# A change to a kernel

A Trainium2 kernel in raw Bass. Each change is traced through the code before it is run; then its result is given, and at the end why.

## The inputs

From the reference program:

~~~python
D_MODEL = 2048
BATCH = 1
SEQ = 256
DEPTH = 1
DEC_BATCH = 8
DEC_SEQ = 8
PAST_LEN = 2048
PAGE_SIZE = 128
HEAD_DIM = 128
CONV_WIDTH = (D_MODEL * 3) // 8
POOL_WIDTH = D_MODEL // 4
CHUNK_WIDTH = D_MODEL - CONV_WIDTH - POOL_WIDTH
CONV_K = 3
CHUNK = 128
N_CHUNK_HEADS = CHUNK_WIDTH // HEAD_DIM
POOL_WINDOWS = (2, 4, 8, 16)
N_POOL_GROUPS = len(POOL_WINDOWS)
POOL_GROUP_DIM = POOL_WIDTH // N_POOL_GROUPS
POOL_BUF = max(POOL_WINDOWS) - 1
IN_WIDTH = 3 * CONV_WIDTH + 2 * CHUNK_WIDTH + POOL_WIDTH
N_EXPERT_GROUPS = 4
EXPERTS_PER_GROUP = 4
N_EXPERTS = N_EXPERT_GROUPS * EXPERTS_PER_GROUP
TOP_K_EXPERT = 2
D_EXPERT = D_MODEL // 4
ALPHA = (2 * DEPTH) ** 0.25
BETA = (8 * DEPTH) ** -0.25
LN_EPS = 1e-5
kernel_name = "hybrid_conv_chunkmlp_pool_hmoe_step"
_drawn_inputs = setup_inputs
def setup_inputs(seed: int = 0) -> dict:
    key = jax.random.key(seed)
    ks = jax.random.split(key, 26)
    f = jnp.float32
    nrm = lambda k, s: jax.random.normal(k, s, f)
    return {
        "x_prompt": nrm(ks[0], (BATCH, SEQ, D_MODEL)),
        "x_sample": nrm(ks[1], (DEC_BATCH, DEC_SEQ, D_MODEL)),
        "state_conv": nrm(ks[2], (DEPTH, DEC_BATCH, CONV_K - 1, CONV_WIDTH)),
        "state_pool": nrm(ks[3], (DEPTH, DEC_BATCH, POOL_BUF, POOL_WIDTH)),
        "w_in": nrm(ks[4], (DEPTH, D_MODEL, IN_WIDTH)) * D_MODEL ** -0.5,
        "conv_w": nrm(ks[5], (DEPTH, CONV_K, CONV_WIDTH)) * CONV_K ** -0.5,
        "sgu_ln_g": 1.0 + 0.1 * nrm(ks[6], (DEPTH, CHUNK_WIDTH)),
        "sgu_ln_b": 0.01 * nrm(ks[7], (DEPTH, CHUNK_WIDTH)),
        "sgu_w": nrm(ks[8], (DEPTH, N_CHUNK_HEADS, CHUNK, CHUNK)) * CHUNK ** -0.5,
        "sgu_b": 1.0 + 0.1 * nrm(ks[9], (DEPTH, N_CHUNK_HEADS, CHUNK)),
        "pool_w": nrm(ks[10], (DEPTH, N_POOL_GROUPS, POOL_GROUP_DIM, POOL_GROUP_DIM)) * POOL_GROUP_DIM ** -0.5,
        "pool_scale": 1.0 + 0.1 * nrm(ks[11], (DEPTH, POOL_WIDTH)),
        "w_out": nrm(ks[12], (DEPTH, D_MODEL, D_MODEL)) * (D_MODEL ** -0.5 * BETA),
        "ln1_g": 1.0 + 0.1 * nrm(ks[13], (DEPTH, D_MODEL)),
        "ln1_b": 0.01 * nrm(ks[14], (DEPTH, D_MODEL)),
        "router_group_w": nrm(ks[15], (DEPTH, D_MODEL, N_EXPERT_GROUPS)) * D_MODEL ** -0.5,
        "router_group_b": 0.01 * nrm(ks[16], (DEPTH, N_EXPERT_GROUPS)),
        "router_expert_w": nrm(ks[17], (DEPTH, D_MODEL, N_EXPERTS)) * D_MODEL ** -0.5,
        "router_expert_b": 0.01 * nrm(ks[18], (DEPTH, N_EXPERTS)),
        "expert_w_gate": nrm(ks[19], (DEPTH, N_EXPERTS, D_MODEL, D_EXPERT)) * D_MODEL ** -0.5,
        "expert_w_up": nrm(ks[20], (DEPTH, N_EXPERTS, D_MODEL, D_EXPERT)) * D_MODEL ** -0.5,
        "expert_w_down": nrm(ks[21], (DEPTH, N_EXPERTS, D_EXPERT, D_MODEL)) * (D_EXPERT ** -0.5 * BETA),
        "ln2_g": 1.0 + 0.1 * nrm(ks[22], (DEPTH, D_MODEL)),
        "ln2_b": 0.01 * nrm(ks[23], (DEPTH, D_MODEL)),
    }
def setup_inputs(seed=0):
    import zlib
    import numpy as np
    out = dict(_drawn_inputs(seed))
    spreads = {}
    factors = {'sgu_ln_b': 5.804,
     'ln1_b': 3.563,
     'router_group_b': 8.0,
     'router_expert_b': 14.886,
     'ln2_b': 5.779}
    for name, (base, spread) in spreads.items():
        noise = np.random.default_rng([zlib.crc32(name.encode()), seed]).standard_normal(out[name].shape)
        drawn = base * np.exp(spread * noise) if base else spread * noise
        out[name] = __import__('jax').numpy.asarray(drawn.astype(out[name].dtype))
    for name, factor in factors.items():
        out[name] = (out[name] * factor).astype(out[name].dtype)
    return out
~~~

## The kernel

This version passes the check below. Parts that the changes do not touch are left out, as marked.

~~~python
import concourse.bass as bass
from concourse import mybir
FP32 = mybir.dt.float32
F32R = mybir.dt.float32r
INT32 = mybir.dt.int32
ALU = mybir.AluOpType
ACT = mybir.ActivationFunctionType
AXX = mybir.AxisListType.X
P = 128
ALPHA = 2 ** 0.25
EPS = 1e-5
class Tally:
    def __init__(self, sem):
        self.sem, self.value, self.base, self.per = sem, 0, 0, None
    def inc(self, instruction):
        instruction.then_inc(self.sem, 1)
        self.value = self.value + 1
        self.base += 1
        return self.value
    def enter(self, turn, per):
        self.start, self.per = self.base, per
        self.value = self.base + turn * per
    def leave(self, turns):
        assert self.base - self.start == self.per, (self.base - self.start, self.per)
        self.base = self.value = self.start + self.per * turns
def hybrid_trunk_kernel(nc, x_prompt, x_sample, state_conv, state_pool, w_in, conv_w, sgu_ln_g,
# ... lines 27 to 30 left out
    D = x_prompt.shape[2]
    SEQ = x_prompt.shape[1]
    NB, NT = x_sample.shape[0:2]
    NTOK = SEQ + NB * NT
    TILES = [(0, P), (P, P), (SEQ, NTOK - SEQ)]
    KT = D // P
    CONV = state_conv.shape[3]
    POOL = state_pool.shape[3]
    CHW = D - CONV - POOL
    CT, HT, PT = CONV // P, CHW // P, POOL // P
    PBUF = state_pool.shape[2]
    WINDOWS = (2, 4, 8, 16)
    NG, NE = rg_w.shape[2], re_w.shape[2]
    EG = NE // NG
    F = w_gate.shape[3]
    FT = F // P
    GW = 2 * P
    CK = 8
    CH = CK * GW
    RING = 3
    G_P, G_V, G_U, G_H, G_C, G_B, G_O = 0, 2, 5, 8, 11, 14, 17
    G_END = G_O + D // GW
    CHUNKS1 = 2 * G_END
# ... lines 54 to 59 left out
    USE = {name: n for n, name in enumerate(uses)}
    USE_O = len(uses)
    USE_R = USE_O + 2 * (G_END - G_O)
    uses = ["bias"] + [f"r{i}{q}" for i in range(3) for q in range(4)] + ["lgT", "lg", "pos"]
    USE.update({name: USE_R + n for n, name in enumerate(uses)})
    USE_E = USE_R + len(uses)
    C = 80
    ROUNDS = -(-NTOK // C)
    STEPS = ROUNDS * NE
    ECH = 12
    LEAD = 6
    BIG = 4096.0
    KB = 1024
    base = (nc.sbuf_base + 63) // 64 * 64
    def at(name, offset, shape, dt=FP32):
        return nc.alloc_sbuf_tensor_at(name, shape, dt, offset=base + offset, align_bytes=4)
    RAW0 = 0
    RING_HI = RAW0 + 6 * 8 * KB
    RING_LO = RING_HI + 24 * KB
    TOK0 = RING_LO + 24 * KB
    XA = TOK0 + 24 * KB
    XT_B = KT * NTOK * 4
    YT_HI0, YT_LO0 = XA + 2 * XT_B, XA + 3 * XT_B
    MISC = XA + 4 * XT_B
    raw = [at(f"raw{s}", RAW0 + s * 8 * KB, [P, CH]) for s in range(6)]
    w_hi = [at(f"w_hi{s}", RING_HI + s * 8 * KB, [P, CH], F32R) for s in range(RING)]
    w_lo = [at(f"w_lo{s}", RING_LO + s * 8 * KB, [P, CH], F32R) for s in range(RING)]
    tok = at("tok", TOK0, [P, 3, D])
    brow = at("brow", TOK0, [P, 3, D])[64:65, 2, 0:HT * P].rearrange("p (h c) -> p h c", h=HT)
    xT_hi = at("xT_hi", XA, [P, KT, NTOK], F32R)
    xT_lo = at("xT_lo", XA + XT_B, [P, KT, NTOK], F32R)
    yT_hi = at("yT_hi", YT_HI0, [P, KT, NTOK], F32R)
    yT_lo = at("yT_lo", YT_LO0, [P, KT, NTOK], F32R)
    ROW = NTOK * 4
    T0 = RAW0 + 24 * KB
    ZW = 2 + SEQ + NB * (2 + NT)
    PW = PBUF + SEQ + NB * (PBUF + NT)
    zext = at("zext", T0, [P, CT, ZW])
# ... lines 98 to 122 left out
    par_nat = at("par_nat", PX1 + CT * (2 * NB + 2 + 2 * NB) * 4, [3 * CT + PT, P])
    lng = at("lng", XA, [P, D])
    lnb = at("lnb", XA + 8 * KB, [P, D])
    mixT = [at(f"mixT{s}", XA + 16 * KB + s * 2 * ROW, [P, 2, NTOK]) for s in range(3)]
    tmp = at("tmp", MISC, [P, PT, NTOK])
    CO = MISC + PT * ROW
    ident = at("ident", CO, [P, P])
    before = at("before", CO + 512, [P, P])
# ... lines 131 to 134 left out
    vstats = at("vstats", CO + 2208, [P, 3, 2, 6])
    vmv = at("vmv", CO + 2352, [P, 3, 2])
    vstd = at("vstd", CO + 2376, [P, 3])
    vrstd = at("vrstd", CO + 2388, [P, 3])
    rcount_i = at("rcount_i", CO + 2400, [P, 16], INT32)
    slots_i = at("slots_i", CO + 1536, [P, P], INT32)
    xstats = at("xstats", MISC, [P, 3, 8, 6])
    rg_nat = at("rg_nat", XA + 24064, [P, KT, NG])
    re_nat = at("re_nat", XA + 24320, [P, KT, NE])
    rw = at("rw", XA + 25344, [P, KT, NG + NE])
    rbias = at("rbias", XA + 26624, [1, NG + NE])
    x1T = at("x1T", XA + 26720, [P, KT, NTOK])
    rbias_all = at("rbias_all", XA + 48384, [1, NG + NE])
    yout = at("yout", XA + 16 * KB, [P, D])
    onehot = at("onehot", XA + 47232, [P, 3, C])
    xg = at("xg", XA + 48 * KB, [P, D])
    xgT_hi = at("xgT_hi", XA + 56 * KB, [P, KT, C], F32R)
    xgT_lo = at("xgT_lo", XA + 64 * KB, [P, KT, C], F32R)
    aT_hi = at("aT_hi", XA + 72 * KB, [P, FT, C], F32R)
    aT_lo = at("aT_lo", XA + 74 * KB, [P, FT, C], F32R)
    silu = at("silu", XA + 76 * KB, [P, F])
    a_sb = at("a_sb", XA + 78 * KB, [P, F])
    lgT = at("lgT", XA + 78 * KB, [NG + NE, 3 * P])
    yrows = [at(f"yrows{i}", RAW0 + 16 * KB * i, [P, 2, D]) for i in range(3)]
    small = [MISC + 576]
    def little(name, shape, dt=FP32):
        n = 4
        for d in shape[1:]:
            n *= d
        t = at(name, small[0], shape, dt)
        small[0] += n
        assert small[0] <= CO
        return t
    logits = little("logits", [P, 3, NG + NE])
    rank = little("rank", [P, 3, STEPS])
    facts = little("facts", [P, 3, NE, 3])
    token_i = little("token_i", [P, 2, 3], INT32)
    token = little("token", [P, 2, 3])
    earlier = little("earlier", [P, 4, 4])
    LG = NG + 1
    most_of = little("most_of", [P, 3 * LG])
    expd = little("expd", [P, 3, NG + NE])
    beaten = at("beaten", XA + 16 * KB, [P, 3 * LG, 4, 8])
    place_in = little("place_in", [P, 3, NG + NE])
    group_of = little("group_of", [P, 3, NG])
    mask = little("mask", [P, 3, NE])
    second = little("second", [P, 3, NE])
    gsum = little("gsum", [P, 3])
    esum = little("esum", [P, 3])
    gb_nat = little("gb_nat", [P, 2, KT])
    norm_bias = little("norm_bias", [P, 3])
    count_max = little("count_max", [P, 1])
    gather_row = little("gather_row", [P, 1], INT32)
    result_rows = little("result_rows", [P, STEPS], INT32)
    result_row = little("result_row", [P, 1], INT32)
    gates = little("gates", [P, STEPS])
    fullest = little("fullest", [P, 2], INT32)
    ps = nc.alloc_psum_tensor("ps", [P, 8, 512], FP32)
    S = nc.alloc_semaphore
    act_step = S("act_step")
    raw_full = [S(f"raw_full{s}") for s in range(6)]
    hi_ready, lo_ready = S("hi_ready"), S("lo_ready")
    w_used = S("w_used")
    x_in = [S(f"x_in{i}") for i in range(3)]
    pool_const = S("pool_const")
    par_in = S("par_in")
    sgu_in = S("sgu_in")
    state_in = S("state_in")
    tb_full = [S(f"tb_full{b}") for b in range(2)]
    tb_free = [S(f"tb_free{b}") for b in range(2)]
    xhi_ready = S("xhi_ready")
    pair_free = [S(f"pair_free{k}") for k in range(3)]
    dve_step = S("dve_step")
# ... lines 208 to 212 left out
    copy_out = S("copy_out")
    sp_turns, pool_turns = S("sp_turns"), S("pool_turns")
    rw_in = S("rw_in")
    gb_nat_in = S("gb_nat_in")
# ... lines 217 to 223 left out
    lgT_pad, lgT_ready, logits_ready = S("lgT_pad"), S("lgT_ready"), S("logits_ready")
# ... lines 225 to 230 left out
    gathered, scattered = S("gathered"), S("scattered")
# ... lines 232 to 238 left out
    ln2_in = S("ln2_in")
# ... lines 240 to 243 left out
    fin_ready = [S(f"fin_ready{i}") for i in range(3)]
    y_out = S("y_out")
    x1_dram = nc.dram_tensor("x1_rows", (NTOK, D), FP32).ap()
    y_dram = nc.dram_tensor("result_rows_dram", (2 * NTOK, D), FP32).ap()
    def tb(n):
        return n % 2, n // 2 + 1
    def wait_read(eng, *names):
        for name in names:
            b, full = tb(USE[name])
            eng.wait_ge(tb_free[b], full)
    def wait_group_read(eng, g):
        eng.wait_ge(pair_free[g % 3], g // 3 + 1)
    win_v = w_in[0].rearrange("(p t) n -> p t n", t=KT)
    wout_v = w_out[0].rearrange("(j p) n -> p j n", p=P)
    COL_P, COL_V = 3 * CONV + 2 * CHW, 3 * CONV + CHW
    x_tiles = [x_prompt[0, 0:P, :], x_prompt[0, P:SEQ, :], x_sample.rearrange("b t d -> (b t) d")]
    HALF_O = (1, 0)
    def wait_alone(eng, sem, value, turns):
        eng.wait_ge(sem, value)
        eng.sem_inc(turns, 1)
    def small_inputs(sp):
# ... lines 265 to 274 left out
        for b in range(NB):
            sp.dma_start(wsb_nat[NT * b:NT * (b + 1), :, NT * b:NT * (b + 1)],
                          sgu_w[0][:, 0:NT, 0:NT].rearrange("h t s -> t h s")).then_inc(sgu_in, 16)
        sp.dma_start(sg_g[:, :], sgu_ln_g[0:1, :].to_broadcast([P, CHW])).then_inc(gb_in, 16)
        sp.dma_start(sg_b[:, :], sgu_ln_b[0:1, :].to_broadcast([P, CHW])).then_inc(gb_in, 16)
        sp.dma_start(new_pool_sample[0][:, 0:PBUF - NT, :], state_pool[0][:, NT:PBUF, :])\
           .then_inc(copy_out, 16)
    def sp_program(sp):
        def load_x(i):
            m = TILES[i][1]
            sp.dma_start(tok[0:m, i, :], x_tiles[i]).then_inc(x_in[i], 16)
        load_x(0)
        load_x(1)
        for c in range(4):
# ... lines 289 to 292 left out
            if c >= RING:
                sp.wait_ge(lo_ready, c - RING + 1)
            g, h = c // 2, c % 2
            sp.dma_start(raw[c % 3][:, :].rearrange("p (t n) -> p t n", t=CK),
                         win_v[:, CK * h:CK * h + CK, COL_P + GW * g:COL_P + GW * (g + 1)])\
              .then_inc(raw_full[c % 3], 16)
        with sp.Fori(0, 5) as s:
            for i in range(6):
                c = 2 * G_V + 6 * s + i
                wait_alone(sp, lo_ready, c - RING + 1, sp_turns)
                k = (2 * G_V + i) % 3
                col = COL_V - CONV * s + GW * (i // 2)
                sp.dma_start(raw[k][:, :].rearrange("p (t n) -> p t n", t=CK),
                             win_v[:, CK * (i % 2):CK * (i % 2) + CK, bass.ds(col, GW)])\
                  .then_inc(raw_full[k], 16)
        def out_chunk(c, k, h, col):
            wait_alone(sp, lo_ready, c - RING + 1, sp_turns)
            sp.dma_start(raw[k][:, :].rearrange("p (t n) -> p t n", t=CK),
                         wout_v[:, CK * h:CK * h + CK, col]).then_inc(raw_full[k], 16)
        with sp.Fori(0, 2) as s:
            for i in range(6):
# ... lines 314 to 338 left out
    def group_products(pe, g, acts, halves, turn=0, turns_at=0, wait_half=None):
# ... lines 340 to 343 left out
        for n in range(2):
            if n and wait_half:
                pe.wait_ge(*wait_half)
            k = (2 * g + n) % 3
            pe.wait_ge(lo_ready, 2 * g + n + 1 + turn * (2 * turns_at))
            wh = w_hi[k][:, :].rearrange("p (t n) -> p t n", t=CK)
            wl = w_lo[k][:, :].rearrange("p (t n) -> p t n", t=CK)
# ... lines 351 to 360 left out
    def pe_mixer(pe):
        def bank_of(n, add=0):
            b, full = tb(n)
            if n >= 2:
                pe.wait_ge(tb_free[b], full - 1 + add)
            return b, ps[:, TB0 + b, :]
        pe.wait_ge(pool_const, 6)
# ... lines 368 to 375 left out
        X, Y = (xT_hi, xT_lo), (yT_hi, yT_lo)
# ... lines 377 to 481 left out
    def split_hi(act, c, turn=0, per=0):
        k = c % 3
        act.wait_ge(raw_full[k], 16 * (c // 3 + 1) + turn * (16 * per // 3))
        if c >= RING:
            act.wait_ge(w_used, c - RING + 1 + turn * per)
        act.activation(w_hi[k][:, :], raw[k][:, :], ACT.Copy).then_inc(hi_ready, 1)
    def split_lo(dve, c, turn=0, per=0):
        k = c % 3
        dve.wait_ge(hi_ready, c + 1 + turn * per)
        dve.tensor_tensor(w_lo[k][:, :], raw[k][:, :], w_hi[k][:, :].bitcast(FP32), ALU.subtract)\
           .then_inc(lo_ready, 1)
    def act_mixer(act):
        def copy_use(name, out, in_of):
            b, full = tb(USE[name])
            act.wait_ge(tb_full[b], full)
            act.activation(out, in_of(ps[:, TB0 + b, :]), ACT.Copy).then_inc(tb_free[b], 1)
        def copy_group(g, out):
            pair = g % 3
            act.wait_ge(w_used, 2 * g + 2)
            act.activation(out, ps[:, 2 * pair:2 * pair + 2, 0:NTOK], ACT.Copy)\
               .then_inc(pair_free[pair], 1)
        def y_hi(first, n):
            act.activation(yT_hi[:, first:first + n, :], tmp[:, 0:n, :], ACT.Copy).then_inc(yhi_ready, 1)
        for i, (t0, m) in enumerate(TILES):
            for q in range(4):
# ... lines 507 to 513 left out
        def sample_new(g2, width, hist):
            return g2.rearrange("p j (b t) -> p j b t", b=NB)[:, :, :, hist:hist + NT]
        for g in range(G_O + 1):
# ... lines 517 to 519 left out
            if g in (1, 2):
# ... lines 521 to 529 left out
                for f in range(2):
                    out = pext[:, 2 * k + f, PBUF + SEQ:PW].rearrange("p (b t) -> p b t", b=NB)
                    last = act.activation(out[:, :, PBUF:PBUF + NT],
                                          ps[:, 2 * k + f, SEQ:NTOK].rearrange("p (b t) -> p b t", b=NB),
                                          ACT.Copy)
                    last.then_inc(pair_free[k] if f else act_step, 1)
            if g == 2:
                copy_use("par", parT[:, :], lambda bank: bank[:, 0:3 * CT + PT])
                for j in range(PT):
# ... lines 539 to 541 left out
                    act.activation(out[:, :, 0:PBUF],
                                   ps[:, TB0 + b, P * j:P * j + NB * PBUF].rearrange("p (b t) -> p b t", b=NB),
                                   ACT.Copy).then_inc(tb_free[b] if j == PT - 1 else act_step, 1)
                copy_use("sconv", zstate[:, :, :],
                         lambda bank: bank[:, 0:CT * 2 * NB].rearrange("p (j c) -> p j c", j=CT))
# ... lines 547 to 566 left out
            if g == 6:
# ... lines 568 to 570 left out
                act.wait_ge(var_ready, 1)
                act.activation(vrstd[:, :], vstd[:, :], ACT.Sqrt).then_inc(std_ready, 1)
            if g == 7:
                act.wait_ge(vn_ready, 3)
# ... lines 575 to 588 left out
            if g == 17:
# ... lines 590 to 595 left out
                act.dma_start(new_conv_sample[0].rearrange("b r c -> (b r) c"), z_out[2:2 + 2 * NB, :])\
                   .then_inc(small_out, 16)
                act.dma_start(lng[:, :], ln1_g[0:1, :].to_broadcast([P, D])).then_inc(gb_in, 16)
                act.dma_start(lnb[:, :], ln1_b[0:1, :].to_broadcast([P, D])).then_inc(gb_in, 16)
                act.dma_start(rg_nat[:, :, :], rg_w[0].rearrange("(p t) n -> p t n", t=KT)).then_inc(rw_in, 16)
                act.dma_start(re_nat[:, :, :], re_w[0].rearrange("(p t) n -> p t n", t=KT)).then_inc(rw_in, 16)
                act.dma_start(rbias[:, 0:NG], rg_b[0:1, :]).then_inc(rw_in, 16)
                act.dma_start(rbias[:, NG:NG + NE], re_b[0:1, :]).then_inc(rw_in, 16)
        def copy_out_group(k, turn=0):
            g = G_O + k
            pair = g % 3
            act.wait_ge(w_used, 2 * g + 2 + 6 * turn)
            if k >= 3 or not isinstance(turn, int):
                b, full = tb(USE_O + 2 * k + 1)
                act.wait_ge(tb_full[b], full - 3 + 3 * turn)
            act.activation(mixT[k % 3][:, :, :], ps[:, 2 * pair:2 * pair + 2, 0:NTOK], ACT.Copy)\
               .then_inc(pair_free[pair], 1)
# ... lines 613 to 621 left out
        act.wait_ge(var_ready, 2)
        act.activation(vrstd[:, :], vstd[:, :], ACT.Sqrt).then_inc(std_ready, 1)
    def dve_mixer(dve):
        steps = Tally(dve_step)
        def link(instruction):
            dve.wait_ge(dve_step, steps.inc(instruction))
        def y_lo(first, n, count):
            dve.wait_ge(yhi_ready, count)
            dve.tensor_tensor(yT_lo[:, first:first + n, :], tmp[:, 0:n, :],
                              yT_hi[:, first:first + n, :].bitcast(FP32), ALU.subtract)\
               .then_inc(ylo_ready, 1)
            dve.wait_ge(ylo_ready, count)
        def norm_scale():
            dve.tensor_scalar(vstd[:, :], vmv[:, :, 1], EPS, None, ALU.add).then_inc(var_ready, 1)
        link(dve.memset(pext[:, :, :], 0.0))
        link(dve.memset(vmv[:, :, :], 1.0))
# ... lines 638 to 649 left out
        def samples(t, j, hist):
            return t[:, j, hist + SEQ:].rearrange("p (b t) -> p b t", b=NB)
        def new(t):
            return t[:, SEQ:NTOK].rearrange("p (b t) -> p b t", b=NB)
        for g in range(G_O + 2):
# ... lines 655 to 694 left out
            if g == 6:
# ... lines 696 to 704 left out
                for i, (t0, m) in enumerate(TILES):
# ... lines 706 to 708 left out
                    dve.scalar_tensor_tensor(out=vtok[0:m, i, :], in0=vtok[0:m, i, :],
                                             scalar=vrstd[0:m, i:i + 1], in1=sg_b[0:m, :],
                                             op0=ALU.mult, op1=ALU.add).then_inc(vn_ready, 1)
            if g in (7, 8, 9):
                k, pair = g - 7, (g - 2) % 3
# ... lines 714 to 765 left out
        def residual(k, turn=0):
# ... lines 767 to 771 left out
            dve.scalar_tensor_tensor(out=tok[:, 0:2, col], in0=tok[:, 0:2, col], scalar=ALPHA,
                                     in1=ps[:, TB0 + b, :].rearrange("p (i c) -> p i c", i=2),
                                     op0=ALU.mult, op1=ALU.add).then_inc(tb_free[b], 1)
            b2, full2 = tb(n + 1)
            dve.wait_ge(tb_full[b2], full2 + 3 * turn)
# ... lines 777 to 795 left out
        gain = gb_nat[:, 0, :].unsqueeze(2)
        dve.tensor_tensor(rw[:, :, 0:NG], rg_nat[:, :, :], gain.to_broadcast([P, KT, NG]), ALU.mult)\
           .then_inc(rw_ready, 1)
        dve.tensor_tensor(rw[:, :, NG:NG + NE], re_nat[:, :, :], gain.to_broadcast([P, KT, NE]), ALU.mult)\
           .then_inc(rw_ready, 1)
        dve.wait_ge(pool_const, 16)
        steps.inc(dve.tensor_copy(facts[:, :, :, 0], token[:, 0, :].unsqueeze(2).to_broadcast([P, 3, NE])))
        residual(6)
        residual(7)
        dve.wait_ge(dve_step, steps.value)
        for i, (t0, m) in enumerate(TILES):
            link(dve.bn_aggr(vmv[0:m, i, :], xstats[0:m, i, :, :].rearrange("p a b -> p (a b)")))
        norm_scale()
        dve.wait_ge(std_ready, 2)
        link(dve.reciprocal(vrstd[:, :], vrstd[:, :]))
        dve.scalar_tensor_tensor(out=norm_bias[:, :], in0=vmv[:, :, 0], scalar=-1.0, in1=vrstd[:, :],
                                 op0=ALU.mult, op1=ALU.mult).then_inc(norm_ready, 1)
        return steps, link
    RAW_BASE = [0, 0, 0]
    for c in range(CHUNKS1):
        RAW_BASE[c % 3] += 1
    def raw_slot(j):
        k = (j + 3) % 6
        return k, RAW_BASE[k] if k < 3 else 0
    HALVES, HRING, HC = 2 * ECH, 2 * RING, CH // 2
    def half(ring, m):
        k = (2 * CHUNKS1 + m) % HRING
        return ring[k // 2][:, HC * (k % 2):HC * (k % 2 + 1)]
    def x_use(n, q):
        b, full = tb(USE_E + q)
        return b, full + 2 * n
    def each_expert(eng, r, step):
        with eng.Fori(0, NE - 1) as e:
            step(r * NE + e, e, False)
        step(r * NE + NE - 1, NE - 1, True)
    def each_round(eng, one_round):
        one_round(0)
        eng.wait_ge(facts_ready, 1)
        most = eng.value_load(fullest[0:1, 0:1], min_val=0, max_val=NTOK)
        with eng.Fori(1, ROUNDS) as r:
            with eng.If(most > r * C):
                one_round(r)
    gate_v = w_gate[0].rearrange("e (p t) f -> p e t f", t=KT)
    up_v = w_up[0].rearrange("e (p t) f -> p e t f", t=KT)
    down_v = w_down[0].rearrange("e (j p) d -> p e j d", p=P)
    FH = F // 2
    def sp_expert(sp, n, e, first):
        one = bass.ds(e, 1)
        for j in range(ECH):
            k, base_ = raw_slot(j)
            if first and j == 3:
                sp.wait_ge(lo_ready, CHUNKS1)
            if first and j == 6:
                for i, (t0, m) in enumerate(TILES):
                    sp.wait_ge(x1_ready[i], 1)
                    sp.dma_start(x1_dram[t0:t0 + m, :], tok[0:m, i, :]).then_inc(x1_stored, 16)
            wait_alone(sp, lo_ready, CHUNKS1 - 10 + 2 * j + n * HALVES, sp_turns)
            if j < 4:
                dst, src = raw[k][:, :].rearrange("p (t f) -> p t f", t=4), gate_v[:, one, 4 * j:4 * j + 4, :]
            elif j < 8:
                h, t = (j - 4) // 2, 8 * (j % 2)
                dst = raw[k][:, :].rearrange("p (t f) -> p t f", t=8)
                src = up_v[:, one, t:t + 8, FH * h:FH * (h + 1)]
            else:
                dst, src = raw[k][:, :].rearrange("p (j d) -> p j d", j=1), down_v[:, one, j - 8:j - 7, :]
            sp.dma_start(dst, src.rearrange("p e t f -> p (e t) f")).then_inc(raw_full[k], 16)
    def sp_experts(sp):
        sp.wait_ge(ylo_ready, 7)
        sp.wait_ge(small_out, 16 * (4 + NB))
        sp_expert(sp, 0, 0, True)
        with sp.Fori(1, NE) as e:
            sp_expert(sp, e, e, False)
        sp.wait_ge(facts_ready, 1)
        most = sp.value_load(fullest[0:1, 0:1], min_val=0, max_val=NTOK)
        with sp.Fori(1, ROUNDS) as r:
            with sp.If(most > r * C):
                with sp.Fori(0, NE) as e:
                    sp_expert(sp, r * NE + e, e, False)
    def sp_finish(sp):
        sp.dma_start(lng[:, :], ln2_g[0:1, :].to_broadcast([P, D])).then_inc(ln2_in, 16)
        sp.dma_start(lnb[:, :], ln2_b[0:1, :].to_broadcast([P, D])).then_inc(ln2_in, 16)
        sp.wait_ge(experts_done, 1)
        for i, (t0, m) in enumerate(TILES):
            for w in range(2):
                sp.dma_start(yrows[i][0:m, w, :], y_dram.rearrange("(t w) d -> t w d", w=2)[t0:t0 + m, w, :])\
                  .then_inc(fin_in[i][w], 16)
        y_tiles = [y_prompt[0, 0:P, :], y_prompt[0, P:SEQ, :], y_sample.rearrange("b t d -> (b t) d")]
        for i, (t0, m) in enumerate(TILES):
            sp.wait_ge(fin_ready[i], 1)
            sp.dma_start(y_tiles[i], tok[0:m, i, :]).then_inc(y_out, 16)
        sp.wait_ge(y_out, 16 * 3)
        sp.wait_ge(copy_out, 16)
        sp.wait_ge(small_out, 16 * (4 + NB))
    def pool_experts(pool):
        pool.wait_ge(ylo_ready, 7)
        for k, src in enumerate((ln1_g, ln1_b)):
            pool.dma_start(gb_nat[:, k, :], src[0].rearrange("(p t) -> p t", t=KT)).then_inc(gb_nat_in, 16)
        for k in range(2):
# ... lines 894 to 899 left out
        for k in range(2):
            pool.tensor_copy(token[:, k, :], token_i[:, k, :]).then_inc(pool_const, 1)
        pool.wait_ge(w_used, CHUNKS1)
        pool.memset(xg[:, :], 0.0).then_inc(xg_zero, 1)
        pool.wait_ge(xg_zero, 1)
# ... lines 905 to 907 left out
        for i in (0, 2):
            m = TILES[i][1]
            pool.wait_ge(xg_ready[i], 1)
            pool.tensor_tensor(tok[0:m, i, :], tok[0:m, i, :], lnb[0:m, :], ALU.add).then_inc(x1_ready[i], 1)
        pool.wait_ge(x1_stored, 16 * 3)
        def gather(n):
            wait_alone(pool, rows_ready, n + 1, pool_turns)
            pool.indirect_dma_start(
                out=xg[0:C, :], out_offset=None, in_=x1_dram,
                in_offset=bass.IndirectOffsetOnAxis(ap=gather_row[0:C, 0:1], axis=0),
                bounds_check=NTOK - 1, oob_is_err=False).then_inc(gathered, 16)
        def step(n, e, last):
            if not last:
                gather(n + 1)
            if not (isinstance(n, int) and n == 0):
                wait_alone(pool, scattered, 16 * n, pool_turns)
                pool.sem_inc(yout_free, 1)
# ... lines 925 to 934 left out
        def one_round(r):
            gather(r * NE)
            step(r * NE, 0, False)
            with pool.Fori(1, NE - 1) as e:
                step(r * NE + e, e, False)
            step(r * NE + NE - 1, NE - 1, True)
        each_round(pool, one_round)
        pool.sem_inc(experts_done, 1)
    def pool_finish(pool):
        for w in range(2):
            pool.wait_ge(fin_in[2][w], 16)
        m = TILES[2][1]
        pool.tensor_tensor(yrows[2][0:m, 0, :], yrows[2][0:m, 0, :], yrows[2][0:m, 1, :], ALU.add)\
            .then_inc(fin_pair, 1)
        for i in range(2):
            pool.wait_ge(fin_gain, i + 1)
            pool.tensor_tensor(tok[:, i, :], tok[:, i, :], lnb[:, :], ALU.add).then_inc(fin_ready[i], 1)
    COUNTS = 5
    def pe_router(pe):
        pe.wait_ge(rw_in, 16 * 4)
        pe.wait_ge(gb_nat_in, 16 * 2)
        b, full = tb(USE["bias"])
        pe.wait_ge(tb_free[b], full - 1)
        for w, col, n in ((rg_nat, 0, NG), (re_nat, NG, NE)):
            out = ps[0:1, TB0 + b, col:col + n]
            for kt in range(KT):
                pe.matmul(out, gb_nat[:, 1, kt:kt + 1], w[:, kt, :], start=(kt == 0), stop=False)
            last = pe.matmul(out, ones[0:1, 0:1], rbias[:, col:col + n], start=False, stop=True)
        last.then_inc(tb_full[b], 1)
        for i, (t0, m) in enumerate(TILES):
            pe.wait_ge(t_ready[i], 1)
            for q in range(4):
                b, full = tb(USE[f"r{i}{q}"])
                pe.wait_ge(tb_free[b], full - 1)
                for t in range(4):
                    last = pe.transpose(ps[:, TB0 + b, P * t:P * t + m], tok[0:m, i, 4 * q + t::KT],
                                        ident[0:m, 0:m])
                last.then_inc(tb_full[b], 1)
        pe.wait_ge(rw_ready, 2)
        pe.wait_ge(bias_ready, 1)
        wait_read(pe, "r22", "r23")
        b, full = tb(USE["lgT"])
        out = ps[0:NG + NE, TB0 + b, 0:NTOK]
        for kt in range(KT):
            pe.matmul(out, rw[:, kt, :], x1T[:, kt, :], start=(kt == 0), stop=False)
        for i, (t0, m) in enumerate(TILES):
            last = pe.matmul(out[:, t0:t0 + m], rbias_all[:, :], ones[0:1, 0:m], start=False, stop=(i == 2))
        last.then_inc(tb_full[b], 1)
        b, full = tb(USE["lg"])
        pe.wait_ge(lgT_ready, 1)
        pe.wait_ge(lgT_pad, 1)
        for i in range(3):
            last = pe.transpose(ps[:, TB0 + b, (NG + NE) * i:(NG + NE) * (i + 1)], lgT[:, P * i:P * (i + 1)],
                                ident[0:NG + NE, 0:NG + NE])
        last.then_inc(tb_full[b], 1)
        pe.wait_ge(mask_ready, 1)
        b, full = tb(USE["pos"])
        pe.wait_ge(tb_free[b], full - 1)
        for i, (t0, m) in enumerate(TILES):
            out = ps[:, TB0 + b, NE * i:NE * (i + 1)]
            for i2 in range(i):
                pe.matmul(out, ones[:, :], mask[:, i2, :], start=(i2 == 0), stop=False)
            last = pe.matmul(out, before[0:m, :], mask[0:m, i, :], start=(i == 0), stop=True)
        last.then_inc(tb_full[b], 1)
        out = ps[:, COUNTS, 0:NE]
        for i, (t0, m) in enumerate(TILES):
            last = pe.matmul(out, ones[0:m, :], mask[0:m, i, :], start=(i == 0), stop=(i == 2))
        last.then_inc(counted, 1)
    GATE, UP, DOWN = 0, 1, 2
    HALF = (UP, GATE)
    def pe_experts(pe):
        def slots(n, e):
            pe.wait_ge(onehot_ready, n + 1)
            for i, (t0, m) in enumerate(TILES):
                fact = facts[0:m, i, e, :] if isinstance(e, int) else \
                    facts[0:m, i, bass.ds(e, 1), :].rearrange("p a b -> p (a b)")
                last = pe.matmul(ps[0:C, UP, 0:3], onehot[0:m, i, :], fact, start=(i == 0), stop=(i == 2))
            last.then_inc(slots_made, 1)
        def tokens(n, q):
            b, full = x_use(n, q)
            if q == 0:
                pe.wait_ge(gathered, 16 * n + 16)
            pe.wait_ge(tb_free[b], full - 1)
            for t in range(4):
                last = pe.transpose(ps[:, TB0 + b, C * t:C * (t + 1)], xg[0:C, 4 * q + t::KT],
                                    ident[0:C, 0:C])
            last.then_inc(tb_full[b], 1)
        def split_product(out, x, w, start, stop):
            pe.matmul(out, x[0], w[0], start=start, stop=False)
            pe.matmul(out, x[1], w[0], start=False, stop=False)
            return pe.matmul(out, x[0], w[1], start=False, stop=stop)
        def step(n, e, last_step):
            for m in range(HALVES):
                j, part = m // 2, m % 2
                pe.wait_ge(lo_ready, CHUNKS1 + m + 1 + n * HALVES)
                if j < 4:
                    b, full = x_use(n, j)
# ... lines 1032 to 1076 left out
        def one_round(r):
            n = r * NE
            slots(n, 0)
            for q in range(4):
                tokens(n, q)
            each_expert(pe, r, step)
        each_round(pe, one_round)
    def act_router(act):
        act.wait_ge(norm_ready, 1)
        act.activation(tok[:, 1, :], tok[:, 1, :], ACT.Identity, bias=norm_bias[:, 1:2],
                       scale=vrstd[:, 1:2]).then_inc(t_ready[1], 1)
        b, full = tb(USE["bias"])
        act.wait_ge(tb_full[b], full)
# ... lines 1090 to 1092 left out
        expert_hi(act, 0, 0)
        for i, (t0, m) in enumerate(TILES):
            for q in range(4):
                b, full = tb(USE[f"r{i}{q}"])
# ... lines 1097 to 1105 left out
        act.wait_ge(tb_free[b], full)
        act.sem_inc(lgT_ready, 1)
        b, full = tb(USE["lg"])
        act.wait_ge(tb_full[b], full)
        act.copy(logits[:, :, :].rearrange("p i n -> p (i n)"), ps[:, TB0 + b, 0:3 * (NG + NE)])\
           .then_inc(tb_free[b], 1)
        act.wait_ge(tb_free[b], full)
        act.sem_inc(logits_ready, 1)
        act.wait_ge(gexp_in, 1)
        act.activation(expd[:, :, :], expd[:, :, :], ACT.Exp).then_inc(gexp_out, 1)
    def expert_hi(act, n, m):
        j, ahead = m // 2 % ECH, m // HALVES
        s, base_ = raw_slot(j)
        act.wait_ge(raw_full[s], 16 * (base_ + j // 6 + 1 + 2 * ahead) + n * 32)
        back = CHUNKS1 - RING + 1 + m // 2 if isinstance(n, int) and n == 0 and m < HRING else \
            CHUNKS1 + m + 1 - HRING
        act.wait_ge(w_used, back + n * HALVES)
        act.copy(half(w_hi, m), raw[s][:, HC * (m % 2):HC * (m % 2 + 1)]).then_inc(hi_ready, 1)
    def act_experts(act):
        act.sem_inc(y_read, 1)
        def tokens_hi(n, q):
            b, full = x_use(n, q)
            act.wait_ge(tb_full[b], full)
            act.copy(xgT_hi[:, 4 * q:4 * q + 4, :],
                           ps[:, TB0 + b, 0:4 * C].rearrange("p (t c) -> p t c", t=4))\
               .then_inc(xg_hi_ready, 1)
        def step(n, e, last_step):
            for m in range(LEAD, HALVES + (0 if last_step else LEAD)):
                expert_hi(act, n, m)
                if m == 9:
                    act.wait_ge(w_used, CHUNKS1 + 8 + n * HALVES)
                    act.activation(silu[0:C, :], ps[0:C, GATE, :], ACT.Silu).then_inc(silu_ready, 1)
                if m in (15, 19):
                    h = (m - 15) // 4
                    act.wait_ge(aT_full, 2 * n + h + 1)
                    act.copy(aT_hi[:, 2 * h:2 * h + 2, :],
                                   ps[:, HALF[h], 0:2 * C].rearrange("p (t c) -> p t c", t=2)).then_inc(aT_hi_ready, 1)
                if m in (19, 21, 23, 25) and not last_step:
                    tokens_hi(n + 1, (m - 19) // 2)
            act.wait_ge(w_used, CHUNKS1 + HALVES + n * HALVES)
            act.wait_ge(yout_free, n + 1)
            for q in range(2):
# ... lines 1148 to 1150 left out
        def one_round(r):
            if not isinstance(r, int):
                for m in range(LEAD):
                    expert_hi(act, r * NE, m)
            for q in range(4):
                tokens_hi(r * NE, q)
            each_expert(act, r, step)
        each_round(act, one_round)
    def act_finish(act):
        for i in range(3):
            act.wait_ge(fin_var, i + 1)
            act.activation(vrstd[:, i:i + 1], vstd[:, i:i + 1], ACT.Sqrt).then_inc(fin_std, 1)
            if i < 2:
                act.wait_ge(fin_scale, i + 1)
                act.activation(tok[:, i, :], tok[:, i, :], ACT.Identity, bias=norm_bias[:, i:i + 1],
                               scale=vrstd[:, i:i + 1]).then_inc(fin_norm, 1)
    def dve_router(dve, steps, link):
        for i in (0, 2):
# ... lines 1169 to 1179 left out
        dve.wait_ge(xg_ready[1], 1)
        dve.tensor_tensor(tok[:, 1, :], tok[:, 1, :], lnb[:, :], ALU.add).then_inc(x1_ready[1], 1)
        for m in range(1, LEAD):
            expert_lo(dve, 0, m)
        def tt(out, a, b, op):
            link(dve.tensor_tensor(out, a, b, op))
# ... lines 1186 to 1192 left out
        SH = [P, 3 * LG, 4, 4]
# ... lines 1194 to 1201 left out
        def by(t):
            return t.rearrange("p i (g j) -> p i g j", g=NG)
# ... lines 1204 to 1212 left out
        steps.inc(dve.tensor_tensor(facts[:, :, :, 1], second[:, :, :],
                                    token[:, 1, :].unsqueeze(2).to_broadcast([P, 3, NE]), ALU.add))
        dve.wait_ge(gexp_out, 1)
        steps.inc(dve.tensor_reduce(gsum[:, :], expd[:, :, 0:NG], AXX, ALU.add))
        tt(expd[:, :, NG:NG + NE], expd[:, :, NG:NG + NE], mask[:, :, :], ALU.mult)
        link(dve.tensor_reduce(esum[:, :], expd[:, :, NG:NG + NE], AXX, ALU.add))
        tt(esum[:, :], esum[:, :], gsum[:, :], ALU.mult)
        link(dve.reciprocal(esum[:, :], esum[:, :]))
        tt(facts[:, :, :, 2], expd[:, :, NG:NG + NE],
           esum[:, :].unsqueeze(2).to_broadcast([P, 3, NE]), ALU.mult)
        b, full = tb(USE["pos"])
        dve.wait_ge(tb_full[b], full)
        dve.scalar_tensor_tensor(
            out=rank[:, :, 0:NE], in0=ps[:, TB0 + b, 0:3 * NE].rearrange("p (i e) -> p i e", i=3),
            scalar=1.0, in1=mask[:, :, :], op0=ALU.add, op1=ALU.mult).then_inc(tb_free[b], 1)
        dve.wait_ge(tb_free[b], full)
    def dve_more_rounds(dve, steps, link):
        for r in range(1, ROUNDS):
            link(dve.tensor_scalar(rank[:, :, NE * r:NE * (r + 1)], rank[:, :, 0:NE],
                                   -float(C * r), None, ALU.add))
        dve.wait_ge(counted, 1)
        link(dve.tensor_reduce(count_max[:, :], ps[:, COUNTS, 0:NE], AXX, ALU.max))
        link(dve.tensor_copy(fullest[:, 0:1], count_max[:, :]))
        dve.sem_inc(facts_ready, 1)
    def expert_lo(dve, n, m):
        s, _ = raw_slot(m // 2 % ECH)
        dve.wait_ge(hi_ready, CHUNKS1 + m + 1 + n * HALVES)
        dve.tensor_tensor(half(w_lo, m), raw[s][:, HC * (m % 2):HC * (m % 2 + 1)],
                          half(w_hi, m).bitcast(FP32), ALU.subtract).then_inc(lo_ready, 1)
    def dve_experts(dve, steps, link):
        def place(n):
            dve.tensor_tensor(onehot[:, :, :], slots[:, 0:C].unsqueeze(1).to_broadcast([P, 3, C]),
                              rank[:, :, bass.ds(n, 1)].to_broadcast([P, 3, C]), ALU.is_equal)\
               .then_inc(onehot_ready, 1)
        def rows(n):
            dve.wait_ge(slots_made, n + 1)
            dve.tensor_scalar(gather_row[0:C, :], ps[0:C, UP, 0:1], BIG, None, ALU.add)
            dve.tensor_scalar(result_rows[0:C, bass.ds(n, 1)], ps[0:C, UP, 1:2], BIG, None, ALU.add)
            dve.tensor_copy(gates[0:C, bass.ds(n, 1)], ps[0:C, UP, 2:3]).then_inc(rows_ready, 1)
        def tokens_lo(n, q):
            b, full = x_use(n, q)
            dve.wait_ge(xg_hi_ready, 4 * n + q + 1)
            dve.tensor_tensor(xgT_lo[:, 4 * q:4 * q + 4, :],
                              ps[:, TB0 + b, 0:4 * C].rearrange("p (t c) -> p t c", t=4),
                              xgT_hi[:, 4 * q:4 * q + 4, :].bitcast(FP32), ALU.subtract)\
               .then_inc(tb_free[b], 1)
        def step(n, e, last_step):
            if not last_step:
                place(n + 1)
            for m in range(LEAD, HALVES + (0 if last_step else LEAD)):
                expert_lo(dve, n, m)
                if m == 7 and not last_step:
                    rows(n + 1)
                if m in (13, 17):
                    h = (m - 13) // 4
                    col = slice(FH * h, FH * (h + 1))
                    dve.wait_ge(w_used, CHUNKS1 + 12 + 4 * h + n * HALVES)
                    if h == 0:
                        dve.wait_ge(silu_ready, n + 1)
# ... lines 1272 to 1284 left out
        def one_round(r):
            n = r * NE
            place(n)
            rows(n)
            if isinstance(r, int):
                dve_more_rounds(dve, steps, link)
            if not isinstance(r, int):
                for m in range(LEAD):
                    expert_lo(dve, n, m)
            for q in range(4):
                tokens_lo(n, q)
            each_expert(dve, r, step)
        each_round(dve, one_round)
    def dve_finish(dve):
        steps = Tally(fin_step)
        def link(instruction):
            dve.wait_ge(fin_step, steps.inc(instruction))
        def add_first(i):
            m = TILES[i][1]
            if i < 2:
                dve.wait_ge(fin_in[i][0], 16)
            else:
                dve.wait_ge(fin_pair, 1)
            link(dve.scalar_tensor_tensor(out=tok[0:m, i, :], in0=tok[0:m, i, :], scalar=ALPHA,
                                          in1=yrows[i][0:m, 0, :], op0=ALU.mult, op1=ALU.add))
        dve.wait_ge(ln2_in, 32)
        add_first(0)
        for i, (t0, m) in enumerate(TILES):
            x = tok[0:m, i, :]
            if i < 2:
                dve.wait_ge(fin_in[i][1], 16)
                link(dve.tensor_tensor(x, x, yrows[i][:, 1, :], ALU.add))
            if 1 <= i:
                dve.wait_ge(fin_norm, i)
                dve.tensor_tensor(tok[:, i - 1, :], tok[:, i - 1, :], lng[:, :], ALU.mult)\
                   .then_inc(fin_gain, 1)
            for q in range(4):
                steps.inc(dve.bn_stats(xstats[0:m, i, q, :], tok[0:m, i, 512 * q:512 * (q + 1)]))
            dve.wait_ge(fin_step, steps.value)
            link(dve.bn_aggr(vmv[0:m, i, :], xstats[0:m, i, 0:4, :].rearrange("p a b -> p (a b)")))
            dve.tensor_scalar(vstd[:, i:i + 1], vmv[:, i, 1:2], EPS, None, ALU.add).then_inc(fin_var, 1)
            if i < 2:
                add_first(i + 1)
            else:
                link(dve.scalar_tensor_tensor(out=x, in0=x, scalar=vmv[0:m, i, 0:1], in1=lng[0:m, :],
                                              op0=ALU.subtract, op1=ALU.mult))
            dve.wait_ge(fin_std, i + 1)
            link(dve.reciprocal(vrstd[:, i:i + 1], vrstd[:, i:i + 1]))
            if i < 2:
                dve.scalar_tensor_tensor(out=norm_bias[:, i:i + 1], in0=vmv[:, i, 0:1], scalar=-1.0,
                                         in1=vrstd[:, i:i + 1], op0=ALU.mult, op1=ALU.mult)\
                   .then_inc(fin_scale, 1)
            else:
                dve.scalar_tensor_tensor(out=x, in0=x, scalar=vrstd[0:m, i:i + 1], in1=lnb[0:m, :],
                                         op0=ALU.mult, op1=ALU.add).then_inc(fin_ready[i], 1)
    with nc.Block() as block:
        @block.sync
        def _(sp):
            sp_program(sp)
            sp_experts(sp)
            sp_finish(sp)
        @block.gpsimd
        def _(pool):
            pool_program(pool)
            pool_experts(pool)
            pool_finish(pool)
        @block.scalar
        def _(act):
            act_mixer(act)
            act_router(act)
            act_experts(act)
            act_finish(act)
        @block.tensor
        def _(pe):
            pe_mixer(pe)
            pe_router(pe)
            pe_experts(pe)
        @block.vector
        def _(dve):
            steps, link = dve_mixer(dve)
            dve_router(dve, steps, link)
            dve_experts(dve, steps, link)
            dve_finish(dve)
_INS = ["x_prompt", "x_sample", "state_conv", "state_pool", "w_in", "conv_w", "sgu_ln_g", "sgu_ln_b",
# ... lines 1369 to 1371 left out
def kernel(**inputs):
# ... lines 1373 to 1378 left out
    for name in _INS:
        a = np.ascontiguousarray(inputs[name])
        arrays[f"in_{name}"] = a
        args.append(nc.dram_tensor(f"in_{name}", a.shape, mb.dt.from_np(a.dtype),
# ... lines 1383 to 1385 left out
    depth, _, rows, conv = inputs["state_conv"].shape
# ... lines 1387 to 1390 left out
    for i, shape in enumerate(outs):
        args.append(nc.dram_tensor(f"out_{i}", shape, mb.dt.float32, kind="ExternalOutput").ap())
# ... lines 1393 to 1396 left out
~~~

## The check

Each version is built for the chip and then run in the instruction-level simulator with its race detector on. The run must end, and the outputs must be finite and agree with the reference within bounds. A version can fail by a data race, a semaphore race, a deadlock, NaN or inf, wrong values, a read of memory that it has not written, or a refusal by the build. The simulator fills memory that was never written with NaN and refuses most reads of bytes that still belong to an earlier tile. The race detector takes semaphore waits and drains, with what follows from them, as order. Queue order serves between TensorE's matmuls and transposes, except in the row-tile case below; on another engine it does not order a compute instruction's write after an earlier compute instruction's read, whatever the distance. It also counts as data races, when nothing orders them, two engines on one PSUM bank and 32-partition quadrant, reads included; two matmuls from different row tiles of one tiling mode into one bank and quadrant; and two Pool instructions in which different Q7 cores both read or both write the same 16 partitions, the cores being counted from each operand's start partition. A wait on an engine's compute instruction covers its earlier compute instructions. Most reads of SBUF or PSUM bytes last written under another tensor's name are refused, padding included.

## Change 1, to the kernel above

~~~diff
--- before.py
+++ after.py
@@ -82,6 +82,7 @@
     YT_HI0, YT_LO0 = XA + 2 * XT_B, XA + 3 * XT_B
     MISC = XA + 4 * XT_B
     raw = [at(f"raw{s}", RAW0 + s * 8 * KB, [P, CH]) for s in range(6)]
+    raw += [at(f"raw{6 + s}", XA + offset, [P, CH]) for s, offset in enumerate((0, 8 * KB, 32 * KB))]
     w_hi = [at(f"w_hi{s}", RING_HI + s * 8 * KB, [P, CH], F32R) for s in range(RING)]
     w_lo = [at(f"w_lo{s}", RING_LO + s * 8 * KB, [P, CH], F32R) for s in range(RING)]
     tok = at("tok", TOK0, [P, 3, D])
@@ -146,7 +147,8 @@
     x1T = at("x1T", XA + 26720, [P, KT, NTOK])
     rbias_all = at("rbias_all", XA + 48384, [1, NG + NE])
     yout = at("yout", XA + 16 * KB, [P, D])
-    onehot = at("onehot", XA + 47232, [P, 3, C])
+    ln2g = at("ln2g", XA + 24 * KB, [P, D])
+    ln2b = at("ln2b", XA + 40 * KB, [P, D])
     xg = at("xg", XA + 48 * KB, [P, D])
     xgT_hi = at("xgT_hi", XA + 56 * KB, [P, KT, C], F32R)
     xgT_lo = at("xgT_lo", XA + 64 * KB, [P, KT, C], F32R)
@@ -184,6 +186,7 @@
     gb_nat = little("gb_nat", [P, 2, KT])
     norm_bias = little("norm_bias", [P, 3])
     count_max = little("count_max", [P, 1])
+    onehot = little("onehot", [P, 3, C])
     gather_row = little("gather_row", [P, 1], INT32)
     result_rows = little("result_rows", [P, STEPS], INT32)
     result_row = little("result_row", [P, 1], INT32)
@@ -192,7 +195,7 @@
     ps = nc.alloc_psum_tensor("ps", [P, 8, 512], FP32)
     S = nc.alloc_semaphore
     act_step = S("act_step")
-    raw_full = [S(f"raw_full{s}") for s in range(6)]
+    raw_full = [S(f"raw_full{s}") for s in range(9)]
     hi_ready, lo_ready = S("hi_ready"), S("lo_ready")
     w_used = S("w_used")
     x_in = [S(f"x_in{i}") for i in range(3)]
@@ -815,8 +818,8 @@
     for c in range(CHUNKS1):
         RAW_BASE[c % 3] += 1
     def raw_slot(j):
-        k = (j + 3) % 6
-        return k, RAW_BASE[k] if k < 3 else 0
+        k = (3, 4, 5, 0, 1, 2, 3, 4, 5, 6, 7, 8)[j]
+        return k, RAW_BASE[k] if k < 3 else 0, 2 if 3 <= k < 6 else 1, 1 if j >= 6 and k < 6 else 0
     HALVES, HRING, HC = 2 * ECH, 2 * RING, CH // 2
     def half(ring, m):
         k = (2 * CHUNKS1 + m) % HRING
@@ -842,14 +845,17 @@
     def sp_expert(sp, n, e, first):
         one = bass.ds(e, 1)
         for j in range(ECH):
-            k, base_ = raw_slot(j)
+            k, _, fills, _ = raw_slot(j)
             if first and j == 3:
                 sp.wait_ge(lo_ready, CHUNKS1)
             if first and j == 6:
                 for i, (t0, m) in enumerate(TILES):
                     sp.wait_ge(x1_ready[i], 1)
                     sp.dma_start(x1_dram[t0:t0 + m, :], tok[0:m, i, :]).then_inc(x1_stored, 16)
-            wait_alone(sp, lo_ready, CHUNKS1 - 10 + 2 * j + n * HALVES, sp_turns)
+            if first and j == 11:
+                sp.wait_ge(lgT_ready, 1)
+            back = ECH // fills
+            wait_alone(sp, lo_ready, CHUNKS1 + 2 + 2 * (j - back) + n * HALVES, sp_turns)
             if j < 4:
                 dst, src = raw[k][:, :].rearrange("p (t f) -> p t f", t=4), gate_v[:, one, 4 * j:4 * j + 4, :]
             elif j < 8:
@@ -872,8 +878,8 @@
                 with sp.Fori(0, NE) as e:
                     sp_expert(sp, r * NE + e, e, False)
     def sp_finish(sp):
-        sp.dma_start(lng[:, :], ln2_g[0:1, :].to_broadcast([P, D])).then_inc(ln2_in, 16)
-        sp.dma_start(lnb[:, :], ln2_b[0:1, :].to_broadcast([P, D])).then_inc(ln2_in, 16)
+        sp.dma_start(ln2g[:, :], ln2_g[0:1, :].to_broadcast([P, D])).then_inc(ln2_in, 16)
+        sp.dma_start(ln2b[:, :], ln2_b[0:1, :].to_broadcast([P, D])).then_inc(ln2_in, 16)
         sp.wait_ge(experts_done, 1)
         for i, (t0, m) in enumerate(TILES):
             for w in range(2):
@@ -946,9 +952,10 @@
         m = TILES[2][1]
         pool.tensor_tensor(yrows[2][0:m, 0, :], yrows[2][0:m, 0, :], yrows[2][0:m, 1, :], ALU.add)\
             .then_inc(fin_pair, 1)
+        pool.wait_ge(ln2_in, 32)
         for i in range(2):
             pool.wait_ge(fin_gain, i + 1)
-            pool.tensor_tensor(tok[:, i, :], tok[:, i, :], lnb[:, :], ALU.add).then_inc(fin_ready[i], 1)
+            pool.tensor_tensor(tok[:, i, :], tok[:, i, :], ln2b[:, :], ALU.add).then_inc(fin_ready[i], 1)
     COUNTS = 5
     def pe_router(pe):
         pe.wait_ge(rw_in, 16 * 4)
@@ -1115,8 +1122,8 @@
         act.activation(expd[:, :, :], expd[:, :, :], ACT.Exp).then_inc(gexp_out, 1)
     def expert_hi(act, n, m):
         j, ahead = m // 2 % ECH, m // HALVES
-        s, base_ = raw_slot(j)
-        act.wait_ge(raw_full[s], 16 * (base_ + j // 6 + 1 + 2 * ahead) + n * 32)
+        s, before_, fills, again = raw_slot(j)
+        act.wait_ge(raw_full[s], 16 * (before_ + again + 1 + fills * ahead) + n * (16 * fills))
         back = CHUNKS1 - RING + 1 + m // 2 if isinstance(n, int) and n == 0 and m < HRING else \
             CHUNKS1 + m + 1 - HRING
         act.wait_ge(w_used, back + n * HALVES)
@@ -1235,7 +1242,7 @@
         link(dve.tensor_copy(fullest[:, 0:1], count_max[:, :]))
         dve.sem_inc(facts_ready, 1)
     def expert_lo(dve, n, m):
-        s, _ = raw_slot(m // 2 % ECH)
+        s = raw_slot(m // 2 % ECH)[0]
         dve.wait_ge(hi_ready, CHUNKS1 + m + 1 + n * HALVES)
         dve.tensor_tensor(half(w_lo, m), raw[s][:, HC * (m % 2):HC * (m % 2 + 1)],
                           half(w_hi, m).bitcast(FP32), ALU.subtract).then_inc(lo_ready, 1)
@@ -1316,7 +1323,7 @@
                 link(dve.tensor_tensor(x, x, yrows[i][:, 1, :], ALU.add))
             if 1 <= i:
                 dve.wait_ge(fin_norm, i)
-                dve.tensor_tensor(tok[:, i - 1, :], tok[:, i - 1, :], lng[:, :], ALU.mult)\
+                dve.tensor_tensor(tok[:, i - 1, :], tok[:, i - 1, :], ln2g[:, :], ALU.mult)\
                    .then_inc(fin_gain, 1)
             for q in range(4):
                 steps.inc(dve.bn_stats(xstats[0:m, i, q, :], tok[0:m, i, 512 * q:512 * (q + 1)]))
@@ -1326,7 +1333,7 @@
             if i < 2:
                 add_first(i + 1)
             else:
-                link(dve.scalar_tensor_tensor(out=x, in0=x, scalar=vmv[0:m, i, 0:1], in1=lng[0:m, :],
+                link(dve.scalar_tensor_tensor(out=x, in0=x, scalar=vmv[0:m, i, 0:1], in1=ln2g[0:m, :],
                                               op0=ALU.subtract, op1=ALU.mult))
             dve.wait_ge(fin_std, i + 1)
             link(dve.reciprocal(vrstd[:, i:i + 1], vrstd[:, i:i + 1]))
@@ -1335,7 +1342,7 @@
                                          in1=vrstd[:, i:i + 1], op0=ALU.mult, op1=ALU.mult)\
                    .then_inc(fin_scale, 1)
             else:
-                dve.scalar_tensor_tensor(out=x, in0=x, scalar=vrstd[0:m, i:i + 1], in1=lnb[0:m, :],
+                dve.scalar_tensor_tensor(out=x, in0=x, scalar=vrstd[0:m, i:i + 1], in1=ln2b[0:m, :],
                                          op0=ALU.mult, op1=ALU.add).then_inc(fin_ready[i], 1)
     with nc.Block() as block:
         @block.sync
~~~

### Trace

1. The hunks in order.
 - `raw` gains slots 6, 7 and 8 at XA+0, XA+8 KB and XA+32 KB, 8 KB each.
 - `onehot` leaves XA+47232. `ln2g` (XA+24 KB) and `ln2b` (XA+40 KB) are new.
 - `onehot` becomes a `little` of 960 bytes after `count_max`.
 - `raw_full` goes from 6 to 9 semaphores.
 - `raw_slot` gets a table and returns four values.
 - `sp_expert` uses `back = ECH // fills` and gains a wait on `lgT_ready` before j = 11.
 - `sp_finish` loads `ln2g`/`ln2b`. `pool_finish` adds `wait_ge(ln2_in, 32)` and reads `ln2b`.
 - `expert_hi` has new `raw_full` arithmetic, and `expert_lo` takes `raw_slot(...)[0]`.
 - `dve_finish` reads `ln2g` and `ln2b`.

2. Sizes. NTOK = 320, KT = 16, XT_B = 20 KB, XA = 120 KB, MISC = XA+80 KB, ROUNDS = 4, STEPS = 64. Littles start at MISC+576 and CO = MISC+5120, so 4544 bytes are available. In order the sizes are 240+768+576+24+24+64+60+240+240+48+192+192+12+12+128+12+4 = 2836. Then come onehot 960, gather_row 4, result_rows 256, result_row 4, gates 256 and fullest 8, giving 4324. That leaves 220 bytes, so `assert small[0] <= CO` holds.

3. Does the moved `onehot` meet a live neighbour? It spans MISC+3412 to MISC+4372, inside `tmp`. `tmp` is read by ACT in `y_hi` and by DVE in `y_lo`. Each `y_lo` waits on `yhi_ready` and then on `ylo_ready`, both on DVE, and `place(0)` runs on DVE after `dve_router`. The tensors pushed 960 bytes further are also written in the expert or late router phase. `xstats` ends at MISC+576, below all of them. No overlap is live in the printed lines; the allocations in lines 98-122 and 131-134 are left out.

4. Map of XA in the expert phase: raw6 0-8 KB, raw7 8-16, yout 16-24, ln2g 24-32, raw8 32-40, ln2b 40-48, xg 48-56, xgT_hi 56-61, xgT_lo 64-69, aT_hi and the rest from 72 up. The tensors used there are disjoint. What remains is who used those bytes before.

5. Slots by hand. j = 0..11 gives k = 3,4,5,0,1,2,3,4,5,6,7,8. Slots 3-5 are filled twice per expert and all others once. CHUNKS1 = 50, and RAW_BASE = 17, 17, 16.
 - j=0, n=0: ACT waits raw_full[3] >= 16. j=6: `again` = 1, so 32. With n=1 these are 48 and 64.
 - j=3, n=0: raw_full[0] >= 16·18 = 288, the 17 mixer loads plus one. n=1: 304.
 - j=5: raw_full[2] >= 16·17 = 272, which is 16 plus one.
 - j=9: 16, then 32. At n=63 it is 1024, the 64th fill.
 - m=24..29 (ahead = 1) touches j = 0..2: 16·(1+2)+32n, the first fill of expert n+1. Correct.

6. Can SP refill a slot before it was read? `expert_lo` leaves lo_ready = 50+m+1+24n, and chunk j is finished at 50+2j+2+24n. SP waits for 52+2(j−back)+24n.
 - k = 3..5, back 6. j=6 at n=0 waits 52, both halves of j=0. j=0 at n=1 waits 64, which is j=6 of expert 0 (50+14). Right.
 - back 12. j=3 at n=1 waits 58, and chunk 3 ends at 58. j=9 at n=1 waits 70, and chunk 9 ends at 70. j=11 at n=63 waits 50+24·63, which is chunk 11 of expert 62 (50+24+24·62). Right.
 The ACT copy reads the same raw half, but `expert_lo` first waits on `hi_ready`, so lo_ready covers both readers.

7. First fills of slots 0-2: j=3 at n=0 now computes 34, a weaker value than before. The line `if first and j == 3: sp.wait_ge(lo_ready, CHUNKS1)` stands just in front, so all 50 mixer chunks have been read. j=4 and j=5 follow on the same queue after that wait.

8. Two DMAs in flight on one raw_full? Each refill waits for the split of the slot's previous contents, and that split waited for the full 16. The Trainium skill's DMA page warns that two DMAs in flight sharing one semaphore can fill each other's count. Here only one is ever outstanding per semaphore, the three new ones included.

9. raw6 and raw7 overlay `lng` and `lnb`, which hold ln1. Is ln1 still being read when j=9 is issued? The computed wait is only 46, which proves nothing about ln1. At j=6, earlier in the same unrolled call, SP does `sp.wait_ge(x1_ready[i], 1)` for all three tiles. x1_ready[0] and [2] are raised by Pool's `lnb` adds and x1_ready[1] by DVE's `lnb` add. Each follows an `xg_ready` wait, and the gain must precede it (those lines are left out). The last ln1 use of every tile is therefore behind SP's waits. `gb_nat` is a separate copy.

10. raw8 (XA+32768 to 40960) lies inside `x1T` (XA+26720 to 47200). The reader is PE: `pe.matmul(out, rw[:, kt, :], x1T[:, kt, :]...)`, whose `last.then_inc(tb_full[b], 1)` completes the group. ACT raises `lgT_ready` only after its copy of that bank, with `act.wait_ge(tb_free[b], full)` before `act.sem_inc(lgT_ready, 1)`. The copy itself is in left-out lines, but lgT exists only from that product. SP waits for lgT_ready before j=11. The x1T writers precede PE's `wait_read(pe, "r22", "r23")`. Ordered.

11. Does that new wait close a cycle? lgT_ready needs the router's transposes, x1T, rw and bias. ACT meets `expert_hi(act, 0, 0)` on the way, and DVE does `expert_lo` for m up to 5. These need chunks 0, 1 and 2 only, all issued long before j=11. SP's waits at j = 6, 7, 8 are 52, 54 and 56, reached by exactly those six halves. PE first needs chunk 11 at m=22, after the router. No cycle.

12. ln2g covers XA+24576 to 32768: re_nat, rw, rbias and part of x1T. ln2b covers XA+40960 to 49152: the rest of x1T, rbias_all (48384) and the old onehot place. SP issues both after expert 0's lgT_ready wait and after `facts_ready`. re_nat is read by DVE before rw_ready, and PE waits for rw_ready before the lgT product. rbias_all is read by the last matmuls of that same product. xg starts at 49152, exactly the end of ln2b. No byte is shared with a live tensor.

13. The readers of ln2: DVE has `dve.wait_ge(ln2_in, 32)` at the head, and Pool now has its own. Both loads together make 32, so the full count is meant. No printed `lng` or `lnb` use is left in the finish, so no read falls on raw6's or raw7's bytes under an old name. SBUF operands of DVE and Pool remain legal, starting at partition 0.

14. The return shape of `raw_slot`: SP unpacks four, ACT four, DVE indexes [0]. `before_` does not shadow `before`. Whether an unseen line calls it cannot be told. PE's printed part uses `half` and `lo_ready` only.

15. The end: yrows cover raw0-5 and wait for `experts_done`. Slots 6-8 are outside them. Skipped rounds skip SP, ACT and DVE alike through the same `most > r * C`, so the n-based counts stay matched.

16. Weighing: counts, refills and overlays all close. The riskiest new access is the first DMA into raw8 over x1T, closed by `sp.wait_ge(lgT_ready, 1)`. Next is raw6/raw7 over ln1, closed by the x1_ready waits at j=6. The remaining doubt is in left-out allocations and lines. The forecast is a pass.

Verdict before the run: it passes the check (chance of passing: 90 in 100).

### Result

The version passed the check.

## Why change 1 passed

A near version failed with a data race:

~~~text
RaceCondition: Single-core race (core 0)
WRITE(ln2g_121) without proper synchronization with prior op READ(yout_120) that updates scattered to 240, but this WRITE only waited on scattered >= 224. Both are SDMA packets (numbered per (queue, engine) ring, over the whole run, in the order their producers registered them): prior is packets on SWDGE queue 0 (qPoolDynamic) engines 0,1,2,3,4,5,6,7,8,9,10,11,12,13,14,15 (#32 on engine 0); current is packets on HWDGE queue of SP (qSPDynamicHW) engines 0,1,2,3,4,5,6,7,8,9,10,11,12,13,14,15 (#266 on engine 0): different DMA queues, and nothing but a waited semaphore orders packets across queues [cut]
[cut]
~~~

From that version to this one:

~~~diff
--- before.py
+++ after.py
@@ -83,5 +83,5 @@
     MISC = XA + 4 * XT_B
     raw = [at(f"raw{s}", RAW0 + s * 8 * KB, [P, CH]) for s in range(6)]
-    raw += [at(f"raw{6 + s}", XA + offset, [P, CH]) for s, offset in enumerate((0, 8 * KB, 32256))]
+    raw += [at(f"raw{6 + s}", XA + offset, [P, CH]) for s, offset in enumerate((0, 8 * KB, 32 * KB))]
     w_hi = [at(f"w_hi{s}", RING_HI + s * 8 * KB, [P, CH], F32R) for s in range(RING)]
     w_lo = [at(f"w_lo{s}", RING_LO + s * 8 * KB, [P, CH], F32R) for s in range(RING)]
@@ -148,6 +148,6 @@
     rbias_all = at("rbias_all", XA + 48384, [1, NG + NE])
     yout = at("yout", XA + 16 * KB, [P, D])
-    ln2g = at("ln2g", XA + 24064, [P, D])
-    ln2b = at("ln2b", XA + 40448, [P, D])
+    ln2g = at("ln2g", XA + 24 * KB, [P, D])
+    ln2b = at("ln2b", XA + 40 * KB, [P, D])
     xg = at("xg", XA + 48 * KB, [P, D])
     xgT_hi = at("xgT_hi", XA + 56 * KB, [P, KT, C], F32R)
~~~

It holds because `ln2g` shares no byte with `yout`. `yout` is `at("yout", XA + 16 * KB, [P, D])`: D = 2048 fp32 is 8192 bytes, so it covers XA+16384 to XA+24576. The line `ln2g = at("ln2g", XA + 24 * KB, [P, D])` starts exactly at its end.

SP issues the ln2 loads before `sp.wait_ge(experts_done, 1)`. Its nearest preceding waits are `facts_ready` and the `lo_ready` waits for weight slots; the `x1_ready` and `lgT_ready` waits stand further back, in expert 0. None says that the latest scatter out of `yout` has finished, so disjoint bytes are what make the early load safe.

The near version put `ln2g` at XA+24064, over the last 512 bytes of `yout`. Its message names exactly this pair: `WRITE(ln2g_121)` from SP's queue against `READ(yout_120)` on `qPoolDynamic`, which brings `scattered` to 240 when only 224 was waited for. At 16 per scatter, that is likely expert 14's scatter.

The deciding rule is in the message: only a waited semaphore orders packets across queues. The Trainium skill's DMA page agrees that only the completion semaphore orders DMAs. In the near version the scatter could send ln2 data as result values on a chip (not run).

The trace in hindsight. The forecast was right. Step 4 decided it: its map sets `yout` at 16-24 and `ln2g` at 24-32, disjoint. Step 12 lists older tenants of those bytes but does not mention `yout` or the early issue before `experts_done`, and step 16 ranks raw8 over `x1T` as the main risk; the near run shows the `yout` border is one.

Step 14 is false in "uses `half` and `lo_ready` only": the printed PE code never calls `half` and also calls `x_use`; printed calls of `half` stand in `expert_hi` and `expert_lo`. The sums and semaphore counts of steps 2, 5, 6, 7 and 9 recount correctly.

Steps 3, 9, 10 and 14 leaned partly on left-out lines; the pass settles those doubts for the simulator.

To carry over. When a load is moved ahead of the wait that ended an earlier phase, compute its destination's first and last byte against every buffer that phase still reads or writes, its DMAs' sources included, because a different queue or engine gives no order.
